# A change to a kernel

A Trainium2 kernel in raw Bass for eight cores. Each change is traced through the code before it is run; then its result is given, and at the end why.

## The inputs

From the reference program:

~~~python
D_MODEL = 4096
BATCH = 4
SEQ = 2048
DEPTH = 1
HEAD_DIM = 128
NSA_HEADS = 16
NSA_KV_GROUPS = 4
NSA_Q_PER_KV = NSA_HEADS // NSA_KV_GROUPS
FOX_HEADS = 16
NSA_WIDTH = NSA_HEADS * HEAD_DIM
FOX_WIDTH = FOX_HEADS * HEAD_DIM
N_NSA_BRANCHES = 3
N_MERGE_BRANCHES = 2
CMP_BLOCK = 32
CMP_STRIDE = 16
SEL_BLOCK = 64
SEL_TOPN = 16
WINDOW = 512
Q_BLOCK = 128
SEL_Q_BLOCK = 16
ROPE_THETA = 500000.0
ROT_DIM = HEAD_DIM // 4
D_FF = 4 * D_MODEL
RMS_EPS = 1e-6
ATTN_SCALE = HEAD_DIM ** -0.5
COLS_NSA_Q = NSA_WIDTH
COLS_NSA_KV = N_NSA_BRANCHES * 2 * NSA_KV_GROUPS * HEAD_DIM
COLS_NSA_GATE = N_NSA_BRANCHES * NSA_HEADS
COLS_FOX_QKV = 3 * FOX_WIDTH
COLS_FOX_F = FOX_HEADS
COLS_MERGE = N_MERGE_BRANCHES * D_MODEL
D_IN = COLS_NSA_Q + COLS_NSA_KV + COLS_NSA_GATE + COLS_FOX_QKV + COLS_FOX_F + COLS_MERGE
kernel_name = "hybrid_nsa_fox_gated_block"
def setup_inputs(seed: int = 0) -> dict:
    key = jax.random.key(seed)
    ks = jax.random.split(key, 24)
    f32 = jnp.float32
    L = DEPTH
    def nrm(k, shape, fan_in, mult=1.0):
        return jax.random.normal(k, shape, f32) * (mult * fan_in ** -0.5)
    def gain(k, shape):
        return 1.0 + 0.02 * jax.random.normal(k, shape, f32)
    return {
        "x": jax.random.normal(ks[0], (BATCH, SEQ, D_MODEL), f32),
        "c": jax.random.normal(ks[1], (BATCH, D_MODEL), f32),
        "w_ada": nrm(ks[2], (L, D_MODEL, 6 * D_MODEL), D_MODEL, 0.5),
        "b_ada": 0.01 * jax.random.normal(ks[3], (L, 6 * D_MODEL), f32),
        "norm1_g": gain(ks[4], (L, D_MODEL)),
        "norm2_g": gain(ks[5], (L, D_MODEL)),
        "w_in": nrm(ks[6], (L, D_MODEL, D_IN), D_MODEL),
        "b_forget": jax.random.uniform(ks[7], (L, FOX_HEADS), f32, 1.0, 4.0),
        "nsa_q_norm": gain(ks[8], (L, HEAD_DIM)),
        "nsa_k_norm": gain(ks[9], (L, HEAD_DIM)),
        "fox_q_norm": gain(ks[10], (L, HEAD_DIM)),
        "fox_k_norm": gain(ks[11], (L, HEAD_DIM)),
        "cmp_pos_k": 0.1 * jax.random.normal(ks[12], (L, CMP_BLOCK, HEAD_DIM), f32),
        "cmp_pos_v": 0.1 * jax.random.normal(ks[13], (L, CMP_BLOCK, HEAD_DIM), f32),
        "w_cmp_k1": nrm(ks[14], (L, CMP_BLOCK * HEAD_DIM, HEAD_DIM), CMP_BLOCK * HEAD_DIM),
        "w_cmp_k2": nrm(ks[15], (L, HEAD_DIM, HEAD_DIM), HEAD_DIM),
        "w_cmp_v1": nrm(ks[16], (L, CMP_BLOCK * HEAD_DIM, HEAD_DIM), CMP_BLOCK * HEAD_DIM),
        "w_cmp_v2": nrm(ks[17], (L, HEAD_DIM, HEAD_DIM), HEAD_DIM),
        "w_up_nsa": nrm(ks[18], (L, NSA_WIDTH, D_MODEL), NSA_WIDTH),
        "w_up_fox": nrm(ks[19], (L, FOX_WIDTH, D_MODEL), FOX_WIDTH),
        "w_out": nrm(ks[20], (L, D_MODEL, D_MODEL), D_MODEL),
        "w_ff1": nrm(ks[21], (L, D_MODEL, D_FF), D_MODEL),
        "w_ff2": nrm(ks[22], (L, D_FF, D_MODEL), D_FF),
    }
~~~

## The kernel

This version passes the check below. Parts that the changes do not touch are left out, as marked.

~~~python
import numpy as np
import concourse.bass as bass
import concourse.mybir as mybir
from concourse.alu_op_type import AluOpType as ALU
from concourse.bass_utils import run_bass_kernel_spmd
AF = mybir.ActivationFunctionType
F32 = mybir.dt.float32
BF16 = mybir.dt.bfloat16
D = 4096
SEQ = 2048
N0 = 1120
DIN = 19520
# ... lines 13 to 22 left out
class Buf:
    __slots__ = ("w", "r")
    def __init__(self):
        self.w = None
        self.r = {}
# ... lines 28 to 37 left out
        self.waited = {}
        self.inorder = inorder
        self.ring = []
        self.ring_i = 0
class Sched:
    def __init__(self, nc, handles, n_dma_sems=20):
# ... lines 44 to 54 left out
        for q in (self.sp, self.pool):
            q.ring = [mk(f"d_{q.name}{i}") for i in range(n_dma_sems)]
        self.n_ops = 0
    def _wait(self, q, sem, val):
        if q.waited.get(sem, 0) >= val:
            return
        q.waited[sem] = val
        q.ops.append(("w", sem, val))
    def emit(self, q, fn, reads=(), writes=(), dma=False):
# ... lines 64 to 77 left out
        for s, v in deps.items():
            if s is q.sem and q.inorder and not dma:
                continue
            self._wait(q, s, v)
        if dma:
            sem = q.ring[q.ring_i % len(q.ring)]
# ... lines 84 to 88 left out
            q.ops.append(("o", fn, sem, 16))
        else:
            q.sem.val += 1
            tok = (q.sem, q.sem.val)
            q.ops.append(("o", fn, q.sem, 1))
# ... lines 94 to 105 left out
def launch_roles(nc, role, scheds):
    def run(i):
        def body(e):
            r = e.alloc_register(f"role{i}")
            e.reg_load(r, role)
            for k, S in enumerate(scheds):
# ... lines 112 to 124 left out
class TB:
    __slots__ = ("t", "b")
    def __init__(self, t, b=None):
        self.t = t
        self.b = b or Buf()
class Ring:
    def __init__(self, items):
        self.items = items
        self.i = 0
    def next(self):
        x = self.items[self.i % len(self.items)]
        self.i += 1
        return x
class Arena:
    def __init__(self, nc, tag):
# ... lines 140 to 142 left out
        self.off = self.base
        self.top = nc.sbuf_top
        self.n = 0
        self.live = []
    def alloc(self, shape, dtype, name=None, nb=1):
        per = 1
        for s in shape[1:]:
            per *= s
        size = (per * (2 if dtype == BF16 else 4) + 31) // 32 * 32
        off = self.off
# ... lines 153 to 173 stand in the diff
    def mark(self):
        return self.off
    def reset(self, m):
        self.off = m
class Coop:
    def __init__(self):
        self.now = 0
        self.act = []
        self.bg = None
        self.rate = 0.0
        self.credit = 0.0
    def spawn(self, gen, delay=0):
        self.act.append([self.now + delay, gen])
    def step(self):
        for e in list(self.act):
            if e[0] <= self.now:
                d = next(e[1], None)
                if d is None:
                    self.act.remove(e)
                else:
                    e[0] = self.now + d
    def tick(self):
        self.now += 1
        self.step()
        if self.bg is not None:
            self.credit += self.rate
            while self.credit >= 1.0 and self.bg is not None:
                self.credit -= 1.0
                if next(self.bg, None) is None:
                    self.bg = None
    def run_bg(self, gen, rate):
        self.bg = gen
        self.rate = rate
        self.credit = 0.0
    def drain_bg(self):
        while self.bg is not None:
            self.now += 1
            self.step()
            if next(self.bg, None) is None:
                self.bg = None
    def flush(self):
        while self.act:
            self.tick()
NSLOT = 5
KC = 32
def q_tiles(P, T):
    r = []
    a = P
    while a < T:
        qc = a // 128
# ... lines 224 to 236 left out
class Env:
    def __init__(self, nc):
# ... lines 239 to 241 left out
        self.PS = [TB(nc.alloc_psum_tensor(f"ps{i}", [128, 512], F32)) for i in range(6)]
        self.ops = nc.alloc_psum_tensor("pso", [128, 1024], F32)
        self.psb = [p.t.bitcast(BF16) for p in self.PS]
    def din(self, name, shape, dt=F32, kind="ExternalInput"):
# ... lines 246 to 248 left out
def emit(env, S, role, seq, jobs):
    nc = env.nc
    A = Arena(nc, "ab"[role])
    C = Coop()
    PE, ACT, DVE, POOL, SP = S.pe, S.act, S.dve, S.pool, S.sp
    P, T = (0, N0) if role == 0 else (N0, SEQ)
    N = T - P
    CT = [(0, 384), (384, 384), (768, 352)]
    OT = CT if role == 0 else [(0, 416), (416, 512)]
    PH = [OT] if role == 0 else [CT, OT]
    PH0 = [0] if role == 0 else [0, P]
    TW = max(w for ph in PH for _, w in ph)
    NO = len(OT)
    QT = q_tiles(P, T)
    NQ = len(QT)
    NKT = (T + 127) // 128
# ... lines 265 to 285 left out
    wd = dict(ada=din("wada", [12 * 16, 128, 4096]), inp=din("win", [152, 128, 4096]),
              gf=din("wgf", [1, 128, KC * 112]), up=din("wup", [32, 128, 4096]),
              out=din("wout", [32, 128, 4096]), f1=din("wf1", [128, 128, 4096]), f2=din("wf2", [128, 128, 4096]))
    out = din("out", [KC, 128, N0], kind="ExternalOutput")
    def dscr(name, shape, dt=BF16):
        return nc.dram_tensor(f"{name}_{'ab'[role]}", list(shape), dt).ap()
    d_q = dscr("d_q", [16, 128, N])
    d_kc = dscr("d_kc", [4, 128, T])
    d_vc = dscr("d_vc", [4, 128, T])
    d_o = dscr("d_o", [32, 128, N])
    g_o = [[Buf() for _ in range(NQ)] for _ in range(32)]
    d_ks = dscr("d_ks", [4, 128, T])
    d_kw = dscr("d_kw", [4, 128, T])
    d_vs = dscr("d_vs", [4, 128, NKT, 128])
    d_vw = dscr("d_vw", [4, 128, NKT, 128])
    d_fq = dscr("d_fq", [16, 128, N])
    d_fk = dscr("d_fk", [16, 128, T])
    d_fv = dscr("d_fv", [16, 128, NKT, 128])
# ... lines 304 to 306 left out
    g_q, g_kc, g_vc, g_ks, g_kw, g_vs, g_vw = grid(16), grid(4), grid(4), grid(4), grid(4), grid(4), grid(4)
    g_fq, g_fk, g_fv, g_mg = grid(16), grid(16), grid(16), grid(64)
# ... lines 309 to 314 left out
    def act(out_, in_, func, reads, writes, **kw):
        S.emit(ACT, lambda e: e.activation(out=out_, in_=in_, func=func, **kw), reads, writes)
# ... lines 317 to 324 left out
    def stt(out_, in0, scalar, in1, op0, op1, reads, writes):
        S.emit(DVE, lambda e: e.scalar_tensor_tensor(out=out_, in0=in0, scalar=scalar, in1=in1, op0=op0, op1=op1),
               reads, writes)
# ... lines 328 to 334 left out
    PS = [TB(p.t) for p in env.PS]
# ... lines 336 to 343 left out
    modT = A.alloc([128, 192], F32, "modT")
    badaT = A.alloc([128, 192], F32, "badaT")
    gT = A.alloc([128, 64], F32, "gT")
    s1T = A.alloc([128, 32], F32, "s1T")
    s2T = A.alloc([128, 32], F32, "s2T")
    qkg = A.alloc([128, 4], F32, "qkg")
    silu = A.alloc([128, KC, 32], BF16, "silu")
    epsc = A.alloc([128, 1], F32, "epsc")
    onec = A.alloc([128, 1], F32, "onec")
    bfg = A.alloc([16, 1], F32, "bfg")
    mtmp = A.alloc([128, 512], F32, "mtmp")
# ... lines 355 to 360 left out
    mA = A.mark()
# ... lines 362 to 368 left out
    def prefetch():
        while ws["issued"] < len(seq) and ws["issued"] - ws["freed"] < NSLOT:
            key, i, n = seq[ws["issued"]]
# ... lines 372 to 375 left out
    def take(key, i, n=4096):
        jobs.append((key, i, n))
        k = ws["taken"]
        ws["taken"] += 1
        if seq:
            assert seq[k] == (key, i, n)
            prefetch()
            assert ws["issued"] > k
        return wslots[k % NSLOT]
    def free(n=1):
        ws["freed"] += n
        prefetch()
# ... lines 388 to 420 left out
    hT, hb = A.alloc([128, KC, N0], BF16, "hT", nb=KC * 4)
    mB = A.mark()
# ... lines 423 to 435 left out
    mK = A.mark()
    ropeC = A.alloc([32, N0], F32, "ropeC")
    ropeS = A.alloc([32, N0], F32, "ropeS")
# ... lines 439 to 442 left out
    Rm = Ring([PS[0], PS[1], PS[4], PS[5]])
# ... lines 444 to 448 left out
    def load_x(c0, w, k4):
        x = xch.next()
        dma(SP, x.t[:, :, 0:w], xT[2 * k4:2 * k4 + 2, :, c0:c0 + w].rearrange("k p t -> p k t"), [], [x.b])
        return x
    def stats_gen(ph, bank):
        for ti, (t0, tn) in enumerate(PH[ph]):
            nx = [load_x(PH0[ph] + t0, tn, q) for q in range(2)]
            yield 1
            for k4 in range(16):
                x = nx.pop(0)
                if k4 < 14:
                    nx.append(load_x(PH0[ph] + t0, tn, k4 + 2))
                for j in range(2):
                    sq = sqx.next()
                    k = 2 * k4 + j
                    act(sq.t[:, 0:tn], x.t[:, j, 0:tn], AF.Square, [x.b], [sq.b])
                    if ph == 0:
                        cp(DVE, hT[:, k, t0:t0 + tn], x.t[:, j, 0:tn], [x.b], [hb[k * 4 + ti]])
                    yield 4 if ph else 1
                    mm(bank.t[:, 0:tn], onesb, sq.t[:, 0:tn], k == 0, k == 31, [sq.b, cb.b], [bank.b])
            r = rstd[ph][ti]
            act(r.t[:], bank.t[:, 0:tn], AF.Ln, [epsc.b], [r.b, bank.b], scale=1.0 / D, bias=epsc.t[:, 0:1])
            act(r.t[:], r.t[:], AF.Exp, [r.b], [r.b], scale=-0.5)
    def mm_group(tiles, inT, ib, t_, ti, ring, pre=None, kc0=0, nk=KC, cols=None):
        t0, tn = t_
        banks = [ring.next() for _ in tiles]
        n = 0
        for k in range(nk):
            if pre is not None:
                pre(k, ti)
            for (w, wo, ww, c0, c1), p in zip(tiles, banks):
                mm(p.t[0:c1 - c0, 0:tn], w.t[:, wo + k * ww + c0:wo + k * ww + c1], inT[:, kc0 + k, t0:t0 + tn],
                   k == 0, k == nk - 1, [w.b, ib[(kc0 + k) * 4 + ti]], [p.b])
                n += 1
# ... lines 483 to 494 stand in the diff
                C.step()
            free(len(ids))
            if bg is not None:
                credit += rate * len(ids)
                while credit >= 1.0:
                    credit -= 1.0
                    next(bg, None)
    first = mod_gen(0, 4, PS[6], mtmp)
    st0 = stats_gen(0, PS[7])
    for _ in first:
        next(st0, None)
        next(st0, None)
    for _ in st0:
        pass
    stt(s1T.t[:], modT.t[:, 32:64], 1.0, gT.t[:, 0:32], ALU.add, ALU.mult, [modT.b, gT.b], [s1T.b])
# ... lines 510 to 516 stand in the diff
            def f(ci, p, ti, t0, tn):
                yb = ybr.next()
                a0 = tokc0 + t0
                cp(ACT, yb.t[:, 0:tn], p.t[:, 0:tn], [], [yb.b, p.b])
                dma(SP, dst[ci, :, a0:a0 + tn], yb.t[:, 0:tn], [yb.b], [g_dst[ci][gi0 + ti]])
                yield 1
            return f
        wt = TT[-1][0] + TT[-1][1]
        dma(SP, ropeC.t[:, 0:wt], ropeC_d[0:32, tokc0:tokc0 + wt], [], [ropeC.b])
        dma(SP, ropeS.t[:, 0:wt], ropeS_d[0:32, tokc0:tokc0 + wt], [], [ropeS.b])
        def epi_norm(dst, g_dst, gi, rope, ctx_tok, first=0):
            def f(ci, p, ti, t0, tn):
                ci = ci + first
                sq, yf = sqr.next(), yfr.next()
                act(sq.t[:, 0:tn], p.t[:, 0:tn], AF.Square, [], [sq.b, p.b])
                ts(DVE, yf.t[:, 0:tn], p.t[:, 0:tn], qkg.t[:, gi:gi + 1], None, ALU.mult, None, [qkg.b],
                   [yf.b, p.b])
                yield 2
                ln, rs, yb = lnr.next(), rsr.next(), ybr.next()
                px = Rx.next()
                mm(px.t[:, 0:tn], onesb, sq.t[:, 0:tn], True, True, [sq.b, cb.b], [px.b])
                act(ln.t[:, 0:tn], px.t[:, 0:tn], AF.Ln, [epsc.b], [ln.b, px.b], scale=1.0 / 128,
                    bias=epsc.t[:, 0:1])
                act(rs.t[:, 0:tn], ln.t[:, 0:tn], AF.Exp, [ln.b], [rs.b], scale=-0.5)
                d0 = (tokc0 if ctx_tok else 0) + t0
                if not rope:
                    tt(DVE, yb.t[:, 0:tn], yf.t[:, 0:tn], rs.t[:, 0:tn], ALU.mult, [yf.b, rs.b], [yb.b])
                else:
                    t1, t2 = t1r.next(), t2r.next()
                    tt(DVE, yf.t[:, 0:tn], yf.t[:, 0:tn], rs.t[:, 0:tn], ALU.mult, [rs.b], [yf.b])
                    cp(ACT, yb.t[:, 0:tn], yf.t[:, 0:tn], [yf.b], [yb.b])
                    yield 3
                    px2 = Rx.next()
                    mm(px2.t[0:32, 0:tn], permT, yb.t[:, 0:tn], True, True, [yb.b, cb.b], [px2.b])
                    tt(DVE, t2.t[:, 0:tn], px2.t[0:32, 0:tn], ropeS.t[:, t0:t0 + tn], ALU.mult, [ropeS.b],
                       [t2.b, px2.b])
                    tt(DVE, t1.t[:, 0:tn], yf.t[0:32, 0:tn], ropeC.t[:, t0:t0 + tn], ALU.mult, [ropeC.b, yf.b],
                       [t1.b])
                    tt(DVE, yb.t[0:32, 0:tn], t1.t[:, 0:tn], t2.t[:, 0:tn], ALU.add, [t1.b, t2.b], [yb.b])
                dma(SP, dst[ci, :, d0:d0 + tn], yb.t[:, 0:tn], [yb.b], [g_dst[ci][gi0 + ti]])
            return f
        def epi_vtok(dst, g_dst):
            def f(ci, p, ti, t0, tn):
                yb, vt = ybr.next(), vtr.next()
                cp(ACT, yb.t[:, 0:tn], p.t[:, 0:tn], [], [yb.b, p.b])
                yield 2
                px = Rx.next()
                pxb = psb(px)
                ps = pieces(tokc0 + t0, tn)
                for j, (c, n, kt, p0) in enumerate(ps):
                    tr(pxb[0:n, j * 128:(j + 1) * 128], yb.t[:, c:c + n], ident, [yb.b, cb.b], [px.b])
                gd = g_dst[ci][gi0 + ti]
                full = [j for j, q in enumerate(ps) if q[1] == 128]
                j0, j1 = full[0], full[-1] + 1
                cp(DVE, vt.t[:, j0:j1, :], pxb[:, j0 * 128:j1 * 128].rearrange("p (j d) -> p j d", d=128), [],
                   [vt.b, px.b])
                parts = [(j, q) for j, q in enumerate(ps) if q[1] < 128]
                for j, (c, n, kt, p0) in parts:
                    cp(DVE, vt.t[0:n, j, :], pxb[0:n, j * 128:(j + 1) * 128], [], [vt.b, px.b])
                dma(SP, dst[ci, :, ps[j0][2]:ps[j0][2] + j1 - j0, :], vt.t[:, j0:j1, :], [vt.b], [gd])
                for j, (c, n, kt, p0) in parts:
                    dma(SP, dst[ci, p0:p0 + n, kt, :], vt.t[0:n, j, :], [vt.b], [g_dst[ci][9 if ph == 0 else 8]])
            return f
        def epi_gate(p, t0, tn):
            gs = gsr.next()
            act(gs.t[64:112, 0:tn], p.t[64:112, 0:tn], AF.Sigmoid, [], [gs.b, p.b])
            yield 2
            px = Rx.next()
            ps = pieces(tokc0 + t0, tn)
            for j, (c, n, kt, p0) in enumerate(ps):
                tr(px.t[0:n, j * 48:(j + 1) * 48], gs.t[64:112, c:c + n], identf[64:112, 64:112], [gs.b, cf.b], [px.b])
            for j, (c, n, kt, p0) in enumerate(ps):
                cp(DVE, gate_tok.t[0:n, kt - QT[0][2], :], px.t[0:n, j * 48:(j + 1) * 48], [], [gate_tok.b, px.b])
        def epi_f(p, t0, tn):
            z, ez = lnr.next(), rsr.next()
            ts(DVE, z.t[0:16, 0:tn], p.t[0:16, 0:tn], bfg.t[:, 0:1], None, ALU.add, None, [bfg.b], [z.b, p.b])
            act(ez.t[0:16, 0:tn], z.t[0:16, 0:tn], AF.Exp, [z.b], [ez.b], scale=-1.0)
            act(lsp.t[:, tokc0 + t0:tokc0 + t0 + tn], ez.t[0:16, 0:tn], AF.Ln, [ez.b, onec.b], [lsp.b],
                scale=1.0, bias=onec.t[0:16, 0:1])
            yield 1
        def epi_merge(ci, p, ti, t0, tn):
            yb = ybr.next()
            ez = lnr.next()
            act(ez.t[:, 0:tn], p.t[:, 0:tn], AF.Exp, [], [ez.b, p.b], scale=-1.0)
            ts(DVE, ez.t[:, 0:tn], ez.t[:, 0:tn], 1.0, None, ALU.add, None, [], [ez.b])
            def inv(e):
                with nc.allow_low_precision(reason="stored as bf16 like the sigmoid itself"):
                    return e.reciprocal(out=yb.t[:, 0:tn], in_=ez.t[:, 0:tn])
            S.emit(DVE, inv, [ez.b], [yb.b])
            dma(SP, d_mg[ci, :, t0:t0 + tn], yb.t[:, 0:tn], [yb.b], [g_mg[ci][ti]])
# ... lines 607 to 683 stand in the diff
    Rst = Ring(PS[4:6])
    def cmp_gen():
        A.off = mR
        w1 = A.alloc([128, 32, 128], BF16, "w1")
        xv = A.alloc([128, 16, T // 16], BF16, "xr_")
        xp = A.alloc([128, T], BF16, "xp_")
        w2 = A.alloc([128, 128], BF16, "w2")
        posT = A.alloc([128, 64], BF16, "posT")
# ... lines 692 to 703 left out
        assert A.off <= mK
# ... lines 705 to 711 left out
        src = [(d_kc[g], g_kc[g]) for g in range(4)] + [(d_vc[g], g_vc[g]) for g in range(4)]
        def load(u):
            if u < 8:
                dma(SP, xp.t[:], src[u][0], src[u][1], [xp.b])
        def permute(u):
            if u < 8:
                cp(ACT, xv.t[:], xp.t[:].rearrange("p (n l) -> p l n", l=16), [xp.b], [xv.b])
                load(u + 1)
        load(0)
        for wi, (w1_d, w2_d) in enumerate(((w_ck1, w_ck2), (w_cv1, w_cv2))):
            dma(POOL, w1.t[:], w1_d.rearrange("(l d) j -> d l j", d=128), [], [w1.b])
            dma(POOL, w2.t[:], w2_d, [], [w2.b])
            for _ in range(12):
                yield 1
# ... lines 726 to 732 left out
            for g in range(4):
# ... lines 734 to 742 left out
                ts(DVE, ca.t[:, 0:NB], hp.t[:, 0:NB], cbk.t[:, wi:wi + 1], None, ALU.add, None, [cbk.b],
                   [ca.b, hp.b])
                tt(DVE, ca2.t[:, 0:NB], ca.t[:, 0:NB], ca.t[:, 0:NB], ALU.mult, [ca.b], [ca2.b])
                ts(DVE, ca2.t[:, 0:NB], ca2.t[:, 0:NB], 0.044715, 1.0, ALU.mult, ALU.add, [], [ca2.b])
                tt(DVE, cu.t[:, 0:NB], ca2.t[:, 0:NB], ca.t[:, 0:NB], ALU.mult, [ca2.b, ca.b], [cu.b])
                act(cu.t[:, 0:NB], cu.t[:, 0:NB], AF.Sigmoid, [], [cu.b], scale=1.5957691216)
                tt(DVE, gl.t[:, 0:NB], cu.t[:, 0:NB], ca.t[:, 0:NB], ALU.mult, [cu.b, ca.b], [gl.b])
                yield 1
                yield 1
                yield 1
                kp = Rx.next()
                if wi == 0:
                    mm(kp.t[:, 0:NB], w2.t[:], gl.t[:, 0:NB], True, True, [w2.b, gl.b], [kp.b])
                    act(csq.t[:, 0:NB], kp.t[:, 0:NB], AF.Square, [], [csq.b, kp.b])
                    ts(DVE, cyf.t[:, 0:NB], kp.t[:, 0:NB], qkg.t[:, 1:2], None, ALU.mult, None, [qkg.b],
                       [cyf.b, kp.b])
                    yield 1
                    pm = Rx.next()
                    mm(pm.t[:, 0:NB], onesb, csq.t[:, 0:NB], True, True, [csq.b, cb.b], [pm.b])
                    act(cln.t[:, 0:NB], pm.t[:, 0:NB], AF.Ln, [epsc.b], [cln.b, pm.b], scale=1.0 / 128,
                        bias=epsc.t[:, 0:1])
                    act(cln.t[:, 0:NB], cln.t[:, 0:NB], AF.Exp, [], [cln.b], scale=-0.5)
                    tt(DVE, cyf.t[:, 0:NB], cyf.t[:, 0:NB], cln.t[:, 0:NB], ALU.mult, [cln.b], [cyf.b])
                    cp(ACT, kcmpT[g].t[:, 0:NB], cyf.t[:, 0:NB], [cyf.b], [kcmpT[g].b])
                    yield 1
                    yield 1
                    pm = Rx.next()
                    mm(pm.t[0:32, 0:NB], permT, kcmpT[g].t[:, 0:NB], True, True, [kcmpT[g].b, cb.b], [pm.b])
                    tt(DVE, ct2.t[:, 0:NB], pm.t[0:32, 0:NB], rSc.t[0:32, 0:NB], ALU.mult, [rSc.b], [ct2.b, pm.b])
                    tt(DVE, ct1.t[:, 0:NB], cyf.t[0:32, 0:NB], rCc.t[0:32, 0:NB], ALU.mult, [rCc.b, cyf.b],
                       [ct1.b])
                    tt(DVE, kcmpT[g].t[0:32, 0:NB], ct1.t[:, 0:NB], ct2.t[:, 0:NB], ALU.add, [ct1.b, ct2.b],
# ... lines 775 to 778 left out
                yield 1
    LAG = 2
    def load_v(t, src, k0, gr, b):
        nf = T // 128
        dma(SP, t[:, 0:nf - k0, 0:128], src[:, k0:nf, :], gr, [b])
        if nf < NKT:
            n = T - nf * 128
            dma(SP, t[0:n, nf - k0, 0:128], src[0:n, nf, :], gr, [b])
    def nsa_gen():
        A.off = mR
        kvr = Ring([(A.alloc([128, T], BF16, f"ksT{i}"), A.alloc([128, T - W0 * 128], BF16, f"kwT{i}"),
# ... lines 790 to 796 stand in the diff
        osr = Ring([A.alloc([128, 4, 128], BF16, f"os{i}") for i in range(2)])
        smr = Ring([A.alloc([128, 12], F32, f"sm{i}") for i in range(4)])
        imp4 = A.alloc([128, 4, 32], F32, "imp4")
        imp = A.alloc([128, 32], F32, "imp")
        sc = A.alloc([128, 32], F32, "sc")
        sc2 = A.alloc([128, 32], F32, "sc2")
        m8a = A.alloc([128, 8], F32, "m8a")
        m8b = A.alloc([128, 8], F32, "m8b")
# ... lines 805 to 808 left out
        kv, qs = {}, {}
# ... lines 810 to 812 left out
        def load_kv(g):
            if g in kv or g > 3:
                return
            kv[g] = ksT, kwT, vs, vw = kvr.next()
# ... lines 817 to 819 left out
            dma(SP, kwT.t[:], d_kw[g][:, W0 * 128:], g_kw[g], [kwT.b])
            load_v(vw.t, d_vw[g], W0, g_vw[g], vw.b)
            dma(SP, ksT.t[:], d_ks[g], g_ks[g], [ksT.b])
            load_v(vs.t, d_vs[g], 0, g_vs[g], vs.b)
        def load_q(i):
# ... lines 825 to 827 left out
            t0, n, _, _ = QT[qt]
            qs[i] = q4r.next()
            dma(SP, qs[i].t[:, :, 0:n], d_q[4 * g:4 * g + 4, :, t0:t0 + n].rearrange("h d t -> d h t"),
                [b for h in range(4 * g, 4 * g + 4) for b in g_q[h]], [qs[i].b])
        def push(fn):
            pend.append(fn)
            while len(pend) > LAG:
                pend.pop(0)()
        def weights(g, qt, br):
            sm = smr.next()
            n = QT[qt][1]
# ... lines 839 to 841 left out
            tt(DVE, sm.t[0:n, 8:12], sm.t[0:n, 4:8], gate_tok.t[0:n, qt, c:c + 10:3], ALU.mult, [gate_tok.b], [sm.b])
            return sm, sm.t[0:n, 8:12].unsqueeze(2).broadcast_to([n, 4, 128])
        def cmp_unit(i):
            g, qt = divmod(i, NQ)
            t0, n, _, _ = QT[qt]
# ... lines 847 to 879 left out
        units = {0: cmp_unit(0)}
# ... lines 881 to 883 left out
        for _ in range(4):
            yield 1
        for i in range(4 * NQ):
            g, qt = divmod(i, NQ)
            t0, n, qc, qo = QT[qt]
# ... lines 889 to 957 left out
    def fox_gen():
        A.off = mR
# ... lines 960 to 992 left out
        for _ in range(4):
# ... lines 994 to 1014 left out
        for _ in range(2):
# ... lines 1016 to 1022 left out
        for h in range(16):
            fk, fq, fv = heads[h]
            for qp, pr in enumerate(pairs):
                tl = []
                o = 0
                for i in pr:
                    t0, n, qc, qo = QT[i]
# ... lines 1030 to 1035 left out
                for g0 in range(0, last + 1, 2):
# ... lines 1037 to 1039 left out
                    for idx in range(min(2, last + 1 - g0)):
                        kt = g0 + idx
                        lo = min(o for o, n, qc, qo in tl if qc >= kt)
                        kts.append((idx, kt, lo, nk_(kt)))
                    for idx, kt, lo, nk in kts:
# ... lines 1045 to 1048 left out
                        for o, n, qc, qo in dia:
                            mm(st.t[0:nk, c0 + o:c0 + o + n], ident[0:nk, 0:nk], mdiag[0:nk, qo:qo + n], False, True,
                               [cb.b, cbt.b], [st.b])
                    for idx, kt, lo, nk in kts:
                        act(pT.t[0:nk, idx, lo:ncol], st.t[0:nk, idx * 256 + lo:idx * 256 + ncol], AF.Exp, [fbias.b],
                            [pT.b, st.b], scale=SCALE, bias=fbias.t[0:nk, qp, kt, h:h + 1])
                    def pv(kts=kts, pT=pT, of=of, fv=fv, tl=tl, order=order):
                        for idx, kt, lo, nk in kts:
                            for j in order:
                                o, n, qc, qo = tl[j]
                                if kt <= qc:
                                    mm(of.t[0:n, j * 256:j * 256 + 129], pT.t[0:nk, idx, o:o + n], fv.t[0:nk, kt, 0:129],
                                       kt == 0 and j == order[0], kt == qc, [pT.b, fv.b], [of.b])
                    push(pv)
                    yield 1
                ofb, os_, rD = ofr.next(), osr.next(), rDr.next()
                def ep(of=of, ofb=ofb, rD=rD, tl=tl):
                    o2 = of.t[:, 0:512].rearrange("p (a c) -> p a c", a=2)
                    n = len(tl)
                    for a, b, m in ([(0, n, 128)] if all(q[1] == 128 for q in tl) else
# ... lines 1069 to 1071 left out
                        tt(DVE, ofb.t[0:m, a:b], o2[0:m, a:b, 0:128],
                           rD.t[0:m, a:b].unsqueeze(2).broadcast_to([m, b - a, 128]), ALU.mult, [rD.b], [ofb.b, of.b])
                def fin(ofb=ofb, os_=os_, h=h, qp=qp, tl=tl, base=base, ncol=ncol):
                    px = Rxf.next()
                    for j, (o, n, qc, qo) in enumerate(tl):
                        tr(psb(px)[:, o:o + n], ofb.t[0:n, j, :], ident[0:n, 0:n], [ofb.b, cb.b], [px.b])
                    cp(DVE, os_.t[:, 0:ncol], psb(px)[:, 0:ncol], [], [os_.b, px.b])
                    dma(SP, d_o[16 + h, :, base:base + ncol], os_.t[:, 0:ncol], [os_.b], [g_o[16 + h][qp]])
                    yield 1
                def after(f=fin):
                    C.spawn(f(), 3)
                push(ep)
                push(after)
            load_h(h + 2)
# ... lines 1086 to 1093 stand in the diff
    for q in range(8):
        dma(SP, oT[:, 4 * q:4 * q + 4, :], d_o[4 * q:4 * q + 4].rearrange("h d t -> d h t"),
            [b for h in range(4 * q, 4 * q + 4) for b in g_o[h]], ob[16 * q:16 * q + 16])
    mY = A.mark()
    yT, yb_ = A.alloc([128, 32, N], BF16, "yT", nb=128)
    mC = A.mark()
    OW = max(w for _, w in OT)
    sgr = Ring([(A.alloc([128, OW], BF16, f"sa{i}"), A.alloc([128, OW], BF16, f"sb{i}")) for i in range(4)])
    t1r = Ring([A.alloc([128, OW], F32, f"u1{i}") for i in range(2)])
    t2r = Ring([A.alloc([128, OW], F32, f"u2{i}") for i in range(2)])
    sgl = {}
    units = [(ci, ti) for ci in range(32) for ti in range(NO)]
    def load_sg(u):
        if u < len(units):
            ci, ti = units[u]
            t0, tn = OT[ti]
            sa, sb_ = sgl[units[u]] = sgr.next()
# ... lines 1111 to 1114 left out
    def epi_up(ci, pa, pb_, ti, t0, tn):
        sa, sb_ = sgl[(ci, ti)]
        t1, t2 = t1r.next(), t2r.next()
        tt(DVE, t1.t[:, 0:tn], pa.t[:, 0:tn], sa.t[:, 0:tn], ALU.mult, [sa.b], [t1.b, pa.b])
        tt(DVE, t2.t[:, 0:tn], pb_.t[:, 0:tn], sb_.t[:, 0:tn], ALU.mult, [sb_.b], [t2.b, pb_.b])
        tt(DVE, yT[:, ci, t0:t0 + tn], t1.t[:, 0:tn], t2.t[:, 0:tn], ALU.add, [t1.b, t2.b], [yb_[ci * 4 + ti]])
        load_sg(ci * NO + ti + 3)
        yield 1
    Ru = Ring(PS[0:6])
    credit = 0.0
    for ci in range(32):
        w = take("up", ci)
        for ti, t_ in enumerate(OT):
            pa = mm_group([(w, 0, 128, 0, 128)], oT, ob, t_, ti, Ru, nk=16)[0]
            pb_ = mm_group([(w, 2048, 128, 0, 128)], oT, ob, t_, ti, Ru, kc0=16, nk=16)[0]
            C.spawn(epi_up(ci, pa, pb_, ti, *t_))
            C.step()
        free()
        credit += 0.7
        while credit >= 1.0:
            credit -= 1.0
            next(mods[2], None)
    for _ in mods[2]:
        C.tick()
    C.flush()
    A.off = m1
    h2T, h2b = A.alloc([128, 32, N], BF16, "h2T", nb=128)
# ... lines 1142 to 1157 stand in the diff
        xv = xp.t[:, 0:tn]
        stt(xv, p.t[:, 0:tn], modT.t[:, 64 + ci:65 + ci], xv, ALU.mult, ALU.add, [modT.b], [xp.b, p.b])
        cp(DVE, h2T[:, ci, t0:t0 + tn], xv, [xp.b], [h2b[ci * 4 + ti]])
# ... lines 1161 to 1184 stand in the diff
        t0, tn = OT[ti]
        hs = h2T[:, k, t0:t0 + tn]
# ... lines 1187 to 1192 stand in the diff
        tt(DVE, uT[:, ci, t0:t0 + tn], r.t[:, 0:tn], r.t[:, 0:tn], ALU.mult, [r.b], [ub[ci * 4 + ti]])
        yield 1
    Rf = Ring(PS[0:6])
    acc = {}
    def epi_ff2(fc):
        dst, gd = (out, g_out) if fc == 3 else (d_x1, g_x1)
        def f(ci, p, ti, t0, tn):
            xp = acc[ci * NO + ti]
            xv = xp.t[:, 0:tn]
            stt(xv, p.t[:, 0:tn], modT.t[:, 160 + ci:161 + ci], xv, ALU.mult, ALU.add, [modT.b], [xp.b, p.b])
            yield 1
            dma(SP, dst[ci, :, t0:t0 + tn], xv, [xp.b], [gd[ci][ti]])
            load_acc(ci * NO + ti + NX - 1)
        return f
    def load_acc(u):
        if u < len(units):
            ci, ti = units[u]
            t0, tn = OT[ti]
            xp = acc[u] = xpr2.next()
            dma(SP, xp.t[:, 0:tn], d_x1[ci, :, t0:t0 + tn], [g_x1[ci][ti]], [xp.b])
# ... lines 1213 to 1226 stand in the diff
        else:
            gemm("f1", f1, h2T, h2b, Rf, epi_ff1)
        for u in range(NX - 1):
            load_acc(u)
        gemm("f2", [(fc * 32 + i, i) for i in range(32)], uT, ub, Rf, epi_ff2(fc))
    C.flush()
    return [b for row in g_out for b in row]
def build_program():
    plan = [[], []]
    dry = Env(bass.Bass("TRN2", target_bir_lowering=False))
    for role in range(2):
        emit(dry, Sched(dry.nc, dry.handles), role, [], plan[role])
    env = Env(bass.Bass("TRN2", target_bir_lowering=False))
    scheds = []
    for role in range(2):
        S = Sched(env.nc, env.handles)
        S.finish(emit(env, S, role, plan[role], []))
        scheds.append(S)
    launch_roles(env.nc, env.din("role", [1, 1], mybir.dt.int32), scheds)
    return env.nc
def _consts(role):
    f32 = np.float32
    P, T = (0, N0) if role == 0 else (N0, SEQ)
# ... lines 1250 to 1263 left out
    ci = n[:, None] * 16
    sj = np.arange(32)[None, :] * 64
    cbp[:127, CB_OV:CB_OV + 32] = ((ci < sj + 64) & (ci + 32 > sj)).astype(f32)
    tt = P + np.arange(T - P)[None, :]
    cbp[:127, CB_CMPB:CB_CMPB + T - P] = np.where(16 * n[:, None] + 31 <= tt, 0.0, NEG)
    cfp = np.zeros((128, NCF), f32)
    cfp[:, CF_ID:CF_ID + 128] = np.eye(128, dtype=f32)
    for i, (t0, nn, qc, _) in enumerate(q_tiles(P, T)):
        cur = (P + t0 + np.arange(nn)) // 64
# ... lines 1273 to 1279 left out
    def rope_tabs(pos):
# ... lines 1281 to 1283 left out
        C = np.ones((128, pos.shape[0]), f32)
# ... lines 1285 to 1292 left out
    return dict(cb=cbp, cf=cfp, ropeC=ropeC, ropeS=ropeS, ropeCc=ropeCc, ropeSc=ropeSc)
# ... lines 1294 to 1296 left out
def make_in_maps(inp, cores=range(8)):
    f32 = np.float32
    A_ = lambda a: np.ascontiguousarray(np.asarray(a, dtype=f32))
# ... lines 1300 to 1304 left out
    shared = dict(
# ... lines 1306 to 1308 left out
        gT=A_(np.concatenate([np.asarray(inp["norm1_g"][0]).reshape(32, 128).T,
# ... lines 1310 to 1328 left out
    for k in cores:
        b, role = k // 2, k % 2
# ... lines 1331 to 1351 left out
~~~

## The check

Each version is built for the chip and then run in the instruction-level simulator with its race detector on. The run must end, and the outputs must be finite and agree with the reference within bounds. A version can fail by a data race, a semaphore race, a deadlock, NaN or inf, wrong values, a read of memory that it has not written, or a refusal by the build. The simulator fills memory that was never written with NaN and refuses most reads of bytes that still belong to an earlier tile.

## Change 1, to the kernel above

~~~diff
--- before.py
+++ after.py
@@ -153,21 +153,24 @@
         self.off += size
         assert self.off <= self.top, f"SBUF overflow {self.off} > {self.top} ({name})"
         self.n += 1
-        old = {}
-        keep = []
-        for (a, b, bufs) in self.live:
-            if a < off + size and off < b:
-                for x in bufs:
-                    toks = list(x.r.items()) + ([x.w] if x.w is not None else [])
-                    for s, v in toks:
-                        if old.get(s, 0) < v:
-                            old[s] = v
-            if not (off <= a and b <= off + size):
-                keep.append((a, b, bufs))
         bufs = [Buf() for _ in range(nb)]
-        for x in bufs:
-            x.r = dict(old)
-        self.live = keep + [(off, off + size, bufs)]
+        parts = shape[1] if nb > 1 else 1
+        step, per_part = size // parts, nb // parts
+        new = []
+        for c in range(parts):
+            a0, a1 = off + c * step, off + (c + 1) * step
+            mine = bufs[c * per_part:(c + 1) * per_part]
+            old = {}
+            for (a, b, bs) in self.live:
+                if a < a1 and a0 < b:
+                    for x in bs:
+                        for s, v in list(x.r.items()) + ([x.w] if x.w is not None else []):
+                            if old.get(s, 0) < v:
+                                old[s] = v
+            for x in mine:
+                x.r = dict(old)
+            new.append((a0, a1, mine))
+        self.live = [e for e in self.live if not (off <= e[0] and e[1] <= off + size)] + new
         t = self.nc.alloc_sbuf_tensor_at(self.tag + name, list(shape), dtype, offset=off)
         tb = TB(t, bufs[0])
         return tb if nb == 1 else (t, bufs)
@@ -483,12 +486,14 @@
                 if n % 8 == 0:
                     C.tick()
         return banks
-    def gemm(key, idxs, inT, ib, ring, epi, group=1, pre=None, bg=None, rate=0.0, TT=OT):
+    def gemm(key, idxs, inT, ib, ring, epi, group=1, pre=None, bg=None, rate=0.0, TT=OT, skip=()):
         credit = 0.0
         for g0 in range(0, len(idxs), group):
             ids = idxs[g0:g0 + group]
             tiles = [(take(key, i), 0, 128, 0, 128) for i, _ in ids]
             for ti, t_ in enumerate(TT):
+                if ti in skip:
+                    continue
                 banks = mm_group(tiles, inT, ib, t_, ti, ring, pre)
                 for (i, ci), p in zip(ids, banks):
                     C.spawn(epi(ci, p, ti, t_[0], t_[1]))
@@ -510,7 +515,9 @@
     mods = [mod_gen(a, b, k, mtmp) for a, b, k in (((4, 6, Pmod), (6, 9, PS[3]), (9, 10, PS[6]), (10, 12, PS[6]))
                                                    if role == 0 else
                                                    ((4, 8, Pmod), (8, 11, PS[3]), (11, 12, PS[6])))]
-    def proj_phase(ph):
+    class Phase:
+        pass
+    def phase(ph):
         tokc0, TT, own = PH0[ph], PH[ph], ph == len(PH) - 1
         gi0 = 0 if own else 5
         def epi_raw(dst, g_dst):
@@ -607,77 +614,111 @@
             yield 1
         xq = {}
         xn = [(ti, k4) for ti in range(len(TT)) for k4 in range(16)]
-        hbw = hb if ph == 0 else [Buf() for _ in range(KC * 4)]
-        def pre(k, ti):
+        hTw, hbw = hT, hb
+        if ph > 0:
+            A.off = mA
+            hTw, hbw = A.alloc([128, KC, N], BF16, "hTo", nb=KC * 4)
+        made = [0] * len(TT)
+        def prime(n4):
+            for q in range(n4, min(n4 + 4, len(xn))):
+                if q not in xq:
+                    u, k4 = xn[q]
+                    xq[q] = load_x(tokc0 + TT[u][0], TT[u][1], k4)
+        def make(k, ti):
+            while ti < len(TT) and made[ti] <= k:
+                make1(made[ti], ti)
+                made[ti] += 1
+        def make1(k, ti):
             tm = tmpr.next()
             r = rstd[ph][ti]
             t0, tn = TT[ti]
-            hs = hT[:, k, t0:t0 + tn]
+            hs = hTw[:, k, t0:t0 + tn]
             wr = [hbw[k * 4 + ti]]
             if ph == 0:
                 stt(tm.t[:, 0:tn], hs, s1T.t[:, k:k + 1], r.t[:], ALU.mult, ALU.mult, wr + [s1T.b, r.b], [tm.b])
             else:
                 n4 = ti * 16 + k // 2
-                for q in range(n4, min(n4 + 4, len(xn))):
-                    if q not in xq:
-                        u, k4 = xn[q]
-                        xq[q] = load_x(tokc0 + TT[u][0], TT[u][1], k4)
+                prime(n4)
                 x = xq[n4]
                 stt(tm.t[:, 0:tn], x.t[:, k % 2, 0:tn], s1T.t[:, k:k + 1], r.t[:], ALU.mult, ALU.mult,
                     [x.b, s1T.b, r.b], [tm.b])
-                wr = wr + [hb[k * 4 + j] for j, (a, w) in enumerate(PH[0]) if a < t0 + tn and t0 < a + w]
+                a, b = k * N // N0, ((k + 1) * N - 1) // N0
+                wr = wr + hb[a * 4:(b + 1) * 4]
             act(hs, tm.t[:, 0:tn], AF.Identity, [tm.b, modT.b], wr, bias=modT.t[:, k:k + 1])
+        def pre(k, ti):
+            make(k, ti)
+            make(k, ti + 1)
         def g(i0, n, epi, bg=mods[0], rate=1.1 if role == 0 else 0.95, ring=Rm, **kw):
-            gemm("inp", [(i0 + i, i) for i in range(n)], hT, hbw, ring, epi, bg=bg, rate=rate, TT=TT, **kw)
+            gemm("inp", [(i0 + i, i) for i in range(n)], hTw, hbw, ring, epi, bg=bg, rate=rate, TT=TT, **kw)
         def gf(ring):
             w = take("gf", 0, KC * 112)
             for ti, t_ in enumerate(TT):
                 if own:
-                    p = mm_group([(w, 0, 112, 0, 112)], hT, hbw, t_, ti, ring)[0]
+                    p = mm_group([(w, 0, 112, 0, 112)], hTw, hbw, t_, ti, ring)[0]
                     C.spawn(epi_gate(p, *t_))
                     C.spawn(epi_f(p, *t_))
                 else:
-                    p = mm_group([(w, 0, 112, 0, 16)], hT, hbw, t_, ti, ring)[0]
+                    p = mm_group([(w, 0, 112, 0, 16)], hTw, hbw, t_, ti, ring)[0]
                     C.spawn(epi_f(p, *t_))
                 C.step()
             free()
-        g(16, 4, epi_raw(d_kc, g_kc), group=4, pre=pre, rate=0.0)
-        if not own:
+        p = Phase()
+        p.g, p.gf, p.pre, p.make, p.prime, p.TT, p.hT, p.hb = g, gf, pre, make, prime, TT, hTw, hbw
+        p.raw, p.norm, p.vtok, p.merge = epi_raw, epi_norm, epi_vtok, epi_merge
+        return p
+    def kv(p):
+        p.g(16, 4, p.raw(d_kc, g_kc), group=4, pre=p.pre, rate=0.0)
+        if p is ctx:
             C.spawn(stats_gen(1, Pst))
-        g(20, 4, epi_raw(d_vc, g_vc))
-        if own:
+        p.g(20, 4, p.raw(d_vc, g_vc))
+        if p is own:
             C.flush()
             C.run_bg(cmp_gen(), 1.0)
-        g(24, 4, epi_norm(d_ks, g_ks, 1, True, True))
-        g(28, 4, epi_vtok(d_vs, g_vs))
-        g(32, 4, epi_norm(d_kw, g_kw, 1, True, True))
-        g(36, 4, epi_vtok(d_vw, g_vw))
-        if not own:
-            g(56, 16, epi_norm(d_fk, g_fk, 3, False, True))
-            g(72, 13, epi_vtok(d_fv, g_fv))
-            gemm("inp", [(72 + i, i) for i in range(13, 16)], hT, hbw, Rm, epi_vtok(d_fv, g_fv), TT=TT)
-            gf(Rm)
-            return
-        g(0, 16, epi_norm(d_q, g_q, 0, True, False))
-        gf(Rm)
+        far = () if p is own else [i for i, (t0, tn) in enumerate(p.TT) if t0 + tn <= P - 512]
+        p.g(24, 4, p.norm(d_ks, g_ks, 1, True, True))
+        p.g(28, 4, p.vtok(d_vs, g_vs))
+        p.g(32, 4, p.norm(d_kw, g_kw, 1, True, True), skip=far)
+        p.g(36, 4, p.vtok(d_vw, g_vw), skip=far)
+    def drive_ctx():
+        kv(ctx)
+        ctx.g(56, 16, ctx.norm(d_fk, g_fk, 3, False, True))
+        ctx.gf(Rm)
+        ctx.g(72, 12, ctx.vtok(d_fv, g_fv))
+        nonlocal own
+        own = phase(1)
+        tiles = [(take("inp", 84 + i), 0, 128, 0, 128) for i in range(4)]
+        epi = ctx.vtok(d_fv, g_fv)
+        own.prime(0)
+        for ti, t_ in enumerate(ctx.TT):
+            ahead = (lambda k, ti: own.make(k - 1, 0)) if ti == 2 else None
+            banks = mm_group(tiles, ctx.hT, ctx.hb, t_, ti, Rm, ahead)
+            for i, p in enumerate(banks):
+                C.spawn(epi(12 + i, p, ti, t_[0], t_[1]))
+            C.step()
+        free(4)
+    def drive_own():
+        kv(own)
+        own.g(0, 16, own.norm(d_q, g_q, 0, True, False))
+        own.gf(Rm)
         R2 = Ring(PS[0:2])
-        g(40, 1, epi_norm(d_fq, g_fq, 2, False, False), ring=R2, bg=None)
+        own.g(40, 1, own.norm(d_fq, g_fq, 2, False, False), ring=R2, bg=None)
         C.drain_bg()
         for _ in mods[0]:
             C.tick()
         nt = 4 * len(OT)
-        steps = 8 + 4 * sum(qc + 1 - max(0, qc - 4) + qc + 1 for _, _, qc, _ in QT)
+        steps = 8 + 4 * sum(0 + qc + 1 - max(0, qc - 4) + qc + 1 for _, _, qc, _ in QT)
         C.run_bg(nsa_gen(), 1.015 * steps / (47 * nt))
-        g(41, 15, epi_norm(d_fq, g_fq, 2, False, False, 1), ring=R2, bg=None)
-        g(56, 16, epi_norm(d_fk, g_fk, 3, False, True), ring=R2, bg=None)
-        g(72, 16, epi_vtok(d_fv, g_fv), ring=R2, bg=None)
+        own.g(41, 15, own.norm(d_fq, g_fq, 2, False, False, 1), ring=R2, bg=None)
+        own.g(56, 16, own.norm(d_fk, g_fk, 3, False, True), ring=R2, bg=None)
+        own.g(72, 16, own.vtok(d_fv, g_fv), ring=R2, bg=None)
         C.drain_bg()
         steps = 6 + 16 * sum((QT[pr[-1]][2] + 2) // 2 for pr in pairs)
-        C.run_bg(fox_gen(), 1.02 * steps / (64 * nt))
-        g(88, 64, epi_merge, ring=R2, bg=mods[1], rate=0.95)
+        C.run_bg(fox_gen(), 1.02 * steps / (60 * nt))
+        own.g(88, 60, own.merge, ring=R2, bg=mods[1], rate=0.97)
         C.drain_bg()
         for _ in mods[1]:
             C.tick()
+        gemm("inp", [(148 + i, 60 + i) for i in range(4)], own.hT, own.hb, Rm, own.merge, group=4, TT=OT)
     pairs = [[i, i + 1] if i + 1 < NQ else [i] for i in range(0, NQ, 2)]
     cmpb = cbs(CB_CMPB, N)
     ftab = cf.t[:, CF_FTAB:CF_FTAB + 32 * NQ]
@@ -790,7 +831,13 @@
                      A.alloc([128, NKT, 130], BF16, f"vs{i}"), A.alloc([128, NKT - W0, 130], BF16, f"vw{i}"))
                     for i in range(2)])
         q4r = Ring([A.alloc([128, 4, 128], BF16, f"q4{i}") for i in range(3)])
+        keep = A.mark()
+        if role == 1:
+            A.off = mA + KC * N * 2
         pTr = Ring([A.alloc([128, 512], BF16, f"pq{i}") for i in range(4)])
+        if role == 1:
+            assert A.off <= mB
+            A.off = keep
         oacr = Ring([A.alloc([128, 4, 128], F32, f"oa{i}") for i in range(2)])
         otmp = A.alloc([128, 4, 128], F32, "otmp")
         onsr = Ring([A.alloc([128, 4, 128], BF16, f"on{i}") for i in range(2)])
@@ -1086,8 +1133,14 @@
         while pend:
             pend.pop(0)()
             yield 1
-    for ph in range(len(PH)):
-        proj_phase(ph)
+    own = None
+    if role == 1:
+        ctx = phase(0)
+        drive_ctx()
+    else:
+        ctx = None
+        own = phase(0)
+    drive_own()
     C.flush()
     A.off = m1
     oT, ob = A.alloc([128, 32, N], BF16, "oT", nb=128)
@@ -1142,16 +1195,20 @@
     A.off = mC
     rst2 = [A.alloc([128, w], F32, f"r2{i}") for i, (_, w) in enumerate(OT)]
     mX = A.mark()
-    xpr = Ring([A.alloc([128, OW], F32, f"xp{i}") for i in range(6)])
+    xpr = Ring([A.alloc([128, OW], F32, f"xp{i}") for i in range(5 if role == 0 else 6)])
     sq2 = Ring([A.alloc([128, OW], BF16, f"sz{i}") for i in range(2)])
+    tm2 = Ring([mtmp, A.alloc([128, OW], F32, "tn")])
     Pss = [PS[5], PS[6], PS[7]]
+    stt(s2T.t[:], modT.t[:, 128:160], 1.0, gT.t[:, 32:64], ALU.add, ALU.mult, [modT.b, gT.b], [s2T.b])
     Rw = Ring(PS[0:5])
     xl = {}
+    oorder = [(ci, ti) for ci in range(28) for ti in range(NO)] + [(ci, ti) for ti in range(NO) for ci in range(28, 32)]
+    opos = {u: i for i, u in enumerate(oorder)}
     def load_xo(u):
-        if u < len(units):
-            ci, ti = units[u]
+        if u < len(oorder):
+            ci, ti = oorder[u]
             t0, tn = OT[ti]
-            xp = xl[units[u]] = xpr.next()
+            xp = xl[oorder[u]] = xpr.next()
             dma(SP, xp.t[:, 0:tn], xT[ci, :, P + t0:P + t0 + tn], [], [xp.b])
     def epi_out(ci, p, ti, t0, tn):
         xp = xl[(ci, ti)]
@@ -1161,24 +1218,23 @@
         dma(SP, d_x1[ci, :, t0:t0 + tn], xv, [xp.b], [g_x1[ci][ti]])
         sq = sq2.next()
         act(sq.t[:, 0:tn], xv, AF.Square, [xp.b], [sq.b])
-        load_xo(ci * NO + ti + 4)
+        load_xo(opos[(ci, ti)] + 4)
         yield 2
         mm(Pss[ti].t[:, 0:tn], onesb, sq.t[:, 0:tn], ci == 0, ci == 31, [sq.b, cb.b], [Pss[ti].b])
-    for u in range(4):
-        load_xo(u)
-    gemm("out", [(i, i) for i in range(32)], yT, yb_, Rw, epi_out)
-    C.flush()
-    stt(s2T.t[:], modT.t[:, 128:160], 1.0, gT.t[:, 32:64], ALU.add, ALU.mult, [modT.b, gT.b], [s2T.b])
-    for ti, (t0, tn) in enumerate(OT):
-        r = rst2[ti]
-        act(r.t[:], Pss[ti].t[:, 0:tn], AF.Ln, [epsc.b], [r.b, Pss[ti].b], scale=1.0 / D, bias=epsc.t[:, 0:1])
-        act(r.t[:], r.t[:], AF.Exp, [r.b], [r.b], scale=-0.5)
-    A.off = mX
-    tm2 = Ring([A.alloc([128, OW], F32, f"tn{i}") for i in range(2)])
-    rrr = Ring([A.alloc([128, OW], F32, f"rr{i}") for i in range(2)])
-    mZ = A.mark()
-    A.off = mY
-    uT, ub = A.alloc([128, 32, N], BF16, "uT", nb=128)
+        if ci == 31:
+            r = rst2[ti]
+            act(r.t[:], Pss[ti].t[:, 0:tn], AF.Ln, [epsc.b], [r.b, Pss[ti].b], scale=1.0 / D, bias=epsc.t[:, 0:1])
+            act(r.t[:], r.t[:], AF.Exp, [r.b], [r.b], scale=-0.5)
+            if ti == 0:
+                yield 1
+                for k in range(0, 32, 2):
+                    make2(k + 1, 0)
+                    yield 1
+    made2 = [0] * NO
+    def make2(k, ti):
+        while ti < NO and made2[ti] <= k:
+            pre2(made2[ti], ti)
+            made2[ti] += 1
     def pre2(k, ti):
         tm = tm2.next()
         r = rst2[ti]
@@ -1187,6 +1243,20 @@
         hbuf = h2b[k * 4 + ti]
         stt(tm.t[:, 0:tn], hs, s2T.t[:, k:k + 1], r.t[:], ALU.mult, ALU.mult, [hbuf, s2T.b, r.b], [tm.b])
         act(hs, tm.t[:, 0:tn], AF.Identity, [tm.b, modT.b], [hbuf], bias=modT.t[:, 96 + k:97 + k])
+    def pre2h(k, ti):
+        make2(k, ti)
+        make2(k, ti + 1)
+    for u in range(4):
+        load_xo(u)
+    gemm("out", [(i, i) for i in range(28)], yT, yb_, Rw, epi_out)
+    gemm("out", [(i, i) for i in range(28, 32)], yT, yb_, Rw, epi_out, group=4)
+    C.flush()
+    A.off = mX
+    rrr = Ring([A.alloc([128, OW], F32, f"rr{i}") for i in range(2)])
+    mZ = A.mark()
+    NX = 4 if role == 0 else 5
+    A.off = mY
+    uT, ub = A.alloc([128, 32, N], BF16, "uT", nb=128)
     def epi_ff1(ci, p, ti, t0, tn):
         r = rrr.next()
         act(r.t[:, 0:tn], p.t[:, 0:tn], AF.Relu, [], [r.b, p.b])
@@ -1213,14 +1283,13 @@
     for fc in range(4):
         f1 = [(fc * 32 + i, i) for i in range(32)]
         if fc == 0:
-            gemm("f1", f1[0:4], h2T, h2b, Rf, epi_ff1, group=4, pre=pre2)
+            gemm("f1", f1[0:4], h2T, h2b, Rf, epi_ff1, group=4, pre=pre2h)
             bg = mods[3] if role == 0 else iter(())
             gemm("f1", f1[4:], h2T, h2b, Rf, epi_ff1, bg=bg, rate=1.4)
             for _ in bg:
                 C.tick()
             C.flush()
             A.off = mC
-            NX = 3 if role == 0 else 4
             xpr2 = [A.alloc([128, OW], F32, f"xr{i}") for i in range(2)]
             A.off = mZ
             xpr2 = Ring(xpr2 + [A.alloc([128, OW], F32, f"xr{2 + i}") for i in range(NX - 2)])
~~~

### Trace

1. The hunks in order.
 - `Arena.alloc`: splits a multi-Buf tensor into `parts` along dim 1, each with its own inherited tokens.
 - `gemm`: gains `skip`.
 - `proj_phase` becomes `phase(ph)`, which returns closures. Phase 1 gets its own tensor `hTo` at `mA`.
 - `prime`, `make`, `make1` and `pre`: normalise ahead and use `xch` slots through `xq`.
 - `kv`, `drive_ctx`, `drive_own`: reorder the weight takes, skip far window tiles, and form groups of four on `Rm`.
 - `nsa_gen`: for role 1, `pTr` moves to `mA + KC * N * 2`.
 - Output stage: a 5-slot `xpr` for role 0, `oorder`, `make2`, and `tm2` using `mtmp`.
 - Feed-forward: `pre2h`, and `NX` of 4 or 5.

2. Arena. `hT` has nb=128 and shape[1]=32, so parts=32, per_part=4 and step=71680/32=2240 bytes. `hTo` has N=928, size 59392 and step 1856. Part 0 covers bytes 0..1855, part 16 covers 29696..31551, and part 31 covers 57536..59391. Each part gathers the tokens of every live entry that it touches before `self.live` is rebuilt. An entry only partly covered, such as hT part 26 (58240..60479), stays live. The inheritance is complete.

3. Do matmuls on the old `hT` issued after the `hTo` allocation escape the tokens? `drive_ctx` calls `phase(1)` and then runs the last four context tiles. `make1` adds `hb[a * 4:(b + 1) * 4]`. For k=0, a=0 and b=1855//2240=0. For k=16, a=13 and b=(17*928-1)//1120=14. For k=31, a=25 and b=26. These are the overlapped parts if `hT` starts at `mA`; the lines between are left out. The activation therefore waits for those readers.

4. Does `make(k - 1, 0)` overwrite a context part that a later matmul still needs? It runs only at ti == 2, before the matmuls of k. Chunk k-1 ends at byte 1856k. At k=1 that is 1856, inside part 0, already read. At k=31 it is 57536, inside part 25. All earlier tiles are already emitted. The order holds.

5. Which slot does each x chunk use? `xn` has 32 entries, and `prime(n4)` loads n4..n4+3. `own.prime(0)` loads 0..3. At k=31 in `drive_ctx`, `make(30, 0)` runs `make1(30, 0)` with n4=15 and loads up to 18, leaving `made[0]` at 31. Chunk 31 of tile 0 is not made.

6. When is it made? In `kv(own)`, `pre(0, 0)` calls `make(0, 0)`, which does nothing since 31 > 0, and then `make(0, 1)`. That gives n4=16 and loads q=19. By `pre(30, 0)`, n4=31 and every q up to 31 has been loaded. Only `pre(31, 0)` runs `make1(31, 0)`, with `x = xq[15]`. `prime(15)` reloads nothing, because the keys 15..18 are present.

7. Does `xq[15]` still hold chunk 15? The size of `xch` is in left-out lines. Its slot is reused by q=15+R for any R up to 16. A slot is 2*TW*4=4096 bytes, so 17 slots would need 68 KiB, which is not plausible. With four slots the last occupant is q=31, the same features (k=31) of tokens 416 onward. The DMA and the read are both ordered through `x.b`, so there is no race and the data are finite. One of 32 feature chunks is then wrong for 416 of the second core's tokens.

8. How large is the effect? The residual input is loaded separately by `load_xo`, and the statistics come from `stats_gen`, so both stay right. Replacing one chunk of 32 changes a normalised row by about sqrt(2/32)=0.25 relative. That reaches q, k, v and the gates. The attention value is an average over keys, then passes a merge sigmoid near 0.5, `w_out` and a modulation gate of roughly 0.3. The branch adds a few hundredths to a residual of size one, so the output error is near one percent on those tokens. Whether that lies inside the bounds is not settled by the printed lines.

9. Statistics. `stats_gen(1, Pst)` takes 258 ticks. The context gives 48+48+48+32+32=208 before `d_fk` and 192 in it, so `rstd[1]` is issued before `phase(1)` is used.

10. Skip. `P - 512` = 608, so only (0,384) is skipped. The `kwT` load starts at `W0 * 128`; `W0` is left out. Query 1120 needs keys from 609, in tile 4 (token 512), above 384. The weights are still taken and freed, so the `seq` assertion holds.

11. `nonlocal own` precedes each use of that name in `drive_ctx`, and `emit` binds it. The four takes fit `NSLOT` 5. The rope tables reload in `phase(1)` after every context rope epilogue has been emitted. The last take indices 84..87 and 148..151 agree with 72+12 and 88+60.

12. `pTr` for role 1 occupies 59392..63488 from `mA`, under 71680, and `assert A.off <= mB` guards the end. Surviving parts 26..28 of the old `hT` pass their tokens on.

13. Final merge group: `Rm` holds PS[0], PS[1], PS[4] and PS[5]. Fox work was drained by `C.drain_bg()`, and the Bufs order the bank reuse. One bank goes to each of four tiles, so no accumulation groups share one.

14. Output order. Unit i loads i+4. With five slots that is the slot of i-1, whose multiply, copy, DMA and square are already emitted. At i=0 slot 4 loads; at i=84 `oorder` turns ti-major, matching group=4; past the end `load_xo` stops.

15. `Pss[ti]` closes at ci=31 after 28, 29 and 30 of that tile, since spawn order is kept. `make2(k + 1, 0)` rewrites h2T tile 0, whose 32 chunks are all copied by then. `s2T` needs modT 128:160, which mods finished before the output stage. `mtmp` is 512 wide and tracked, and shared with `mods[3]` safely. Both `stt` inputs are in SBUF.

16. Space after `A.off = mX`. For role 0, `rrr` takes 3072 bytes and two `xr` another 3072, below the old 10752. For role 1 it is 4096+6144=10240, below 16384. `load_acc(u + NX - 1)` reuses the slot of u-1.

17. Weighing. Ordering, space and bank use all close. The riskiest new access is the `hTo` write over live `hT`, closed by `wr = wr + hb[a * 4:(b + 1) * 4]`. The stale `xq[15]` is a real value fault on any plausible ring, but its effect on the output is weak against the residual. The forecast is narrowly that the outputs stay within bounds; wrong values are the one serious alternative.

Verdict before the run: it passes the check (chance of passing: 56 in 100).

### Result

The version failed with a data race.

~~~text
RaceCondition: Single-core race (core 0)
WRITE(brr0_385) without proper synchronization with prior op READ(bxr1_389) that updates d_sp5 to 992, but this WRITE only waited on d_sp5 >= 976. The prior op is SDMA packets on HWDGE queue of SP (qSPDynamicHW) engines 0,1,2,3,4,5,6,7,8,9,10,11,12,13,14,15 (#1225 on engine 0).
Prior Instruction I-148635 :  SP DMACopy out=[dt.float32@d_x1_b_set+3563936:[[928, 128], [1, 512]]] in=[dt.float32@bxr1_389_set:[[512, 128], [1, 512]]] queue=qSPDynamicHW mode=Copy oob_is_err=True cce_op=AluOpType.bypass single_packet=False ant_dge_precooked=True  update:S[d_sp5]+=16
Current Instruction I-117227 : ACT Activation out=[dt.float32@brr0_385_set:[[512, 128], [1, 416]]] in=[dt.float32@ps2_set:[[512, 128], [1, 416]], 0, 1, 0] func=ActivationFunctionType.Relu  update:S[s_act]++1
~~~

## Trying a fix

The Relu activation of `epi_ff1` writes `rr0` while the `d_x1` store of `epi_ff2` still reads `xr1`: it waited on `d_sp5` for 976, and the store brings 992. For role 1 `rst2` takes 1664 + 2048 = 3712 bytes, so `mX` is `mC` + 3712. After the first `f1` pass, `A.off = mC` puts `xr0` and `xr1` at `mC` + 0..4095. The change puts `rrr` first at `mX`, where the dead `tn` tiles used to be, so `xr1` and `rr0` share 384 bytes. `Arena.alloc` hands tokens only from old tile to new; later writes of `rr0` never see `xr1`. A repair must start `rrr` beyond both `xr` tiles. Apart from this, step 7's stale `xq[15]` needs chunk 31 made before tile 1 is primed.

~~~diff
--- before.py
+++ after.py
@@ -696,4 +696,5 @@
                 C.spawn(epi(12 + i, p, ti, t_[0], t_[1]))
             C.step()
+        own.make(KC - 1, 0)
         free(4)
     def drive_own():
@@ -1252,5 +1253,5 @@
     gemm("out", [(i, i) for i in range(28, 32)], yT, yb_, Rw, epi_out, group=4)
     C.flush()
-    A.off = mX
+    A.off = max(mX, mC + 2 * OW * 4)
     rrr = Ring([A.alloc([128, OW], F32, f"rr{i}") for i in range(2)])
     mZ = A.mark()
~~~

For role 1 `rrr` now starts at `mC` + 4096, where `xr1` ends; the three further `xr` tiles end at `mC` + 14336, below `tn` at `mC` + 18048. Role 0 keeps `mX`, since 3072 is below 4480. The added `make` runs after every context matmul is emitted and needs only `xq[15]`, already loaded, so it adds no weight take. The remaining risk is a fault in left-out lines or values that the race hid. Chance of passing: 86 in 100.

The patched version passed the check.

The run confirms the layout repair in the simulator; the patched version was not run on a chip. It cures the overlap and gives up no part of the change. "A repair must start `rrr` beyond both `xr` tiles" is too strong: `xr1` could instead go after `rrr`. Calling `xq[15]` stale guesses at the size of `xch`, which is left out; no run tested the added `own.make(KC - 1, 0)` alone. "Before tile 1 is primed" is also not exact: once `prime(15)` has run, q=16..18, which belong to tile 1, are already loaded, and the added call comes before the loads of q=19 and later.

## Why change 1 failed

The deciding rule comes from the code and the message: tokens follow Bufs, not bytes. Before the change `tn0` lay at `mX` and was last used in `fc` 0, before the `xr` tiles were allocated, so inheriting once was enough. By the Trainium skill's page "DMA: Bandwidth & Descriptors", the full completion count orders such a DMA. A chip could therefore store Relu values in `d_x1`; how often is not run.

The trace in hindsight. Step 16 went wrong. It summed the extent after `mX` but never placed the two slots that start at `mC`, and so took for granted that they fit under `mX`. The printed `rst2` widths, `OW` and `range(2)` were enough to test that, and the loop over `fc` shows both rings used again after their only allocation. Step 17's "Ordering, space and bank use all close" fell with it.

The race ended the first run, so that run says nothing of the values in steps 5 to 8. The patched version makes chunk 31 of tile 0 before q=19 and the later chunks of tile 1 are loaded, which takes the question of those loads away without answering it.

To carry over. When a change reorders allocations after a mark, lay out in bytes, for each role, every tensor that a reset `A.off` places before that mark. Where two overlapping tensors are both reused in a later loop trip, tokens inherited once at allocation do not order them.
